# A change to a kernel

A Trainium2 kernel in raw Bass. Each change is traced through the code before it is run; then its result is given, and at the end why.

## The inputs

From the reference program:

~~~python
D_MODEL = 1024
BATCH = 1
SEQ = 2048
DEPTH = 1
DEC_BATCH = 1
DEC_SEQ = 64
PAST_LEN = 4096
CHUNK = 64
MIX_WIDTH = D_MODEL
A_WIDTH = MIX_WIDTH // 2
A_HEAD_DIM = 64
A_HEADS = A_WIDTH // A_HEAD_DIM
A_KV_HEADS = A_HEADS // 4
A_GROUP = A_HEADS // A_KV_HEADS
A_KV_WIDTH = A_KV_HEADS * A_HEAD_DIM
WINDOW = 128
WIN_CHUNKS = WINDOW // CHUNK
ROT_DIM = A_HEAD_DIM // 4
ROPE_THETA = 500000.0
M_WIDTH = MIX_WIDTH - A_WIDTH
M_HEADS = 4
M_HEAD_DIM = M_WIDTH // M_HEADS
CONV_WIDTH = 4
N_GROUPS = 4
EXPERTS_PER_GROUP = 8
N_EXPERTS = N_GROUPS * EXPERTS_PER_GROUP
TOP_K_INNER = 2
D_EXPERT = D_MODEL // 2
MOE_BLOCK = 128
EPS = 1e-6
SPLIT_SIZES = (A_WIDTH, A_KV_WIDTH, A_KV_WIDTH, 2 * M_WIDTH, M_WIDTH, M_HEADS, M_HEADS, M_WIDTH)
SPLIT_OFFSETS = tuple(int(o) for o in np.cumsum(SPLIT_SIZES)[:-1])
D_IN = sum(SPLIT_SIZES)
kernel_name = 'stream_hybrid_swa_sink_mlstm_hmoe_step'
~~~

The reference program's inputs, by name, type and shape:

~~~text
x_prompt: float32 [1, 2048, 1024]
x_sample: float32 [1, 64, 1024]
c_prompt: float32 [1, 1024]
c_sample: float32 [1, 1024]
cache_win_k: float32 [1, 1, 128, 2, 64]
cache_win_v: float32 [1, 1, 128, 2, 64]
state_conv: float32 [1, 1, 3, 1024]
state_C: float32 [1, 1, 4, 128, 128]
state_n: float32 [1, 1, 4, 128]
state_m: float32 [1, 1, 4]
w_ada: float32 [1, 1024, 6144]
b_ada: float32 [1, 6144]
g_norm_mix: float32 [1, 1024]
g_norm_ffn: float32 [1, 1024]
w_in: float32 [1, 1024, 2824]
attn_sinks: float32 [1, 8]
conv_w: float32 [1, 4, 1024]
conv_b: float32 [1, 1024]
b_igate: float32 [1, 4]
b_fgate: float32 [1, 4]
g_mhnorm: float32 [1, 512]
w_out: float32 [1, 1024, 1024]
w_router_group: float32 [1, 1024, 4]
b_router_group: float32 [1, 4]
w_router_expert: float32 [1, 1024, 32]
b_router_expert: float32 [1, 32]
w_exp_gate: float32 [1, 32, 1024, 512]
w_exp_up: float32 [1, 32, 1024, 512]
w_exp_down: float32 [1, 32, 512, 1024]
g_final: float32 [1024]
~~~

## The kernel

This version passes the check below. Parts that the changes do not touch are left out, as marked.

~~~python
from contextlib import ExitStack
import concourse.bass as bass
from concourse import mybir
F32 = mybir.dt.float32
I32 = mybir.dt.int32
U32 = mybir.dt.uint32
ALU = mybir.AluOpType
ACT = mybir.ActivationFunctionType
AX = mybir.AxisListType
P = 128
D = 1024
KT = D // P
SEQ, DEC, PAST = 2048, 64, 4096
NPT = SEQ // P
NT = NPT + 1
SAMPLE = NT - 1
# ... lines 17 to 21 left out
MH, MD = 4, 128
CW = 4
NG, EPG = 4, 8
NE = NG * EPG
# ... lines 26 to 28 left out
NB = NE * CAP
SLOTS = NB * P
TRASH = 2 * NT * P
EPS = 1e-6
# ... lines 33 to 39 stand in the diff
    def __call__(self, ins):
        self.n += 1
        ins.then_inc(self.s, 1)
        self.eng.wait_ge(self.s, self.base + self.n)
def has(t):
    return not isinstance(t, int) or 0 <= t < NT
# ... lines 46 to 63 left out
def past(v):
    return not isinstance(v, int) or v > 0
def upto(v):
    return min(v, NT) if isinstance(v, int) else v
def build(nc, a, o):
    with ExitStack() as ctx:
        def sb(name, shape, dt=F32):
            return ctx.enter_context(nc.sbuf_tensor(name, shape, dt))
        def dram(name, shape):
            return nc.dram_tensor(name, shape, F32, kind="Internal").ap()
        S, spare = {}, {}
        def sem(name):
            if name not in S:
                S[name] = ctx.enter_context(nc.semaphore(name))
            return S[name]
# ... lines 79 to 101 left out
        iotas = sb("iotas", [P, NG + 2 * NE])
# ... lines 103 to 119 left out
        xr = sb("xr", [P, D])
# ... lines 121 to 124 left out
        og = sb("og", [P, MH, MD])
# ... lines 126 to 130 left out
        smf = sm[:, :, :].rearrange("p a b -> p (a b)")
        yf = y[:, :, :].rearrange("p a b -> p (a b)")
# ... lines 133 to 135 left out
        kTs = sb("kTs", [P, P])
# ... lines 137 to 142 stand in the diff
        C_s = sb("C_sa", [P, MH, MD + 1])
        mix = sb("mix", [P, D])
        mT = sb("mT", [P, KT, P])
        num = sb("num", [P, MH, MD + 1])
# ... lines 147 to 157 left out
        nr = sb("nr", [P, 8])
# ... lines 159 to 180 left out
        xg, xT, aT, eT, yrow = xr, hT, qT, wT, mix
        f_r = [[big[:, (4 * i + j) * D:(4 * i + j + 1) * D] for j in range(4)] for i in range(2)]
        f_g = [sb("f_g0", [P, 2]), sb("f_g1", [P, 2])]
        b0 = ctx.enter_context(nc.psum_tensor("b0", [P, 512], F32))
        b1 = ctx.enter_context(nc.psum_tensor("b1", [P, 512], F32))
        b2 = ctx.enter_context(nc.psum_tensor("b2", [P, 512], F32))
        b34 = ctx.enter_context(nc.psum_tensor("b34", [P, 1024], F32))
        b56 = ctx.enter_context(nc.psum_tensor("b56", [P, 1024], F32))
        b7 = ctx.enter_context(nc.psum_tensor("b7", [P, 512], F32))
# ... lines 190 to 203 left out
        def _(sp):
# ... lines 205 to 262 left out
            def load_x(t, p):
                if isinstance(t, int) and t == 0:
                    return
                if past(t):
                    sp.wait_ge(sem("g_n1"), t)
# ... lines 268 to 270 left out
            def load_rope(t, p):
                if past(t):
                    sp.wait_ge(sem("rope_ok"), t)
                move("rope_in", rope_t[:], a["rope"][rows(t), :])
# ... lines 275 to 290 left out
            def states(t, p):
                if isinstance(t, int) and t in (NPT - 1, SAMPLE):
                    s_ = "p" if t < NPT else "s"
                    sp.wait_ge(sem("state_ok"), 1 + (t == SAMPLE))
# ... lines 295 to 297 left out
            def stores(t, p):
                sp.wait_ge(sem("h2"), t + 1)
                move("st_done", x1_d[rows(t), :], xr[:])
                move("st_done", h2_d[rows(t), :], mix[:])
                if isinstance(t, int) and t == NPT - 1:
                    modrow(row_gate, 1, 2)
# ... lines 304 to 314 stand in the diff
                if has(t - 1):
# ... lines 316 to 318 left out
            def weights(e, k):
                for j, name in enumerate(("w_g", "w_u", "w_d")):
                    src = a[name][e] if isinstance(e, int) else a[name][bass.ds(e, 1), :, :]
                    pat = "(p k) n -> p (k n)" if isinstance(e, int) else "a (p k) n -> p (a k n)"
                    move(f"we_in{k}", we[k][j], src.rearrange(pat, p=P))
            sp.wait_ge(sem("g_o"), NT)
# ... lines 325 to 374 left out
            sp.wait_ge(sem("y_out0"), 16 * (NPT // 2 + 1))
            sp.wait_ge(sem("y_out1"), 16 * (NPT // 2))
# ... lines 377 to 381 left out
        def _(pool):
            st = Steps(pool, sem("pool_step"))
            def rotate(t, p):
                pool.wait_ge(sem("rope_in"), 16 * (t + 1))
                pool.wait_ge(sem("c_q"), t + 1)
# ... lines 387 to 394 left out
                pool.tensor_tensor(qk[:, :, 0:ROT], rt[:, 0, :, :], rt[:, 1, :, :], ALU.add).then_inc(sem("rope_ok"), 1)
                if past(t):
                    pool.wait_ge(sem("g_pv1"), t)
                apart(pool)
                pool.tensor_copy(vk[p][:], qkv[:, 10:12, :]).then_inc(sem("vk_ok"), 1)
            def scatter(t, p):
# ... lines 401 to 406 left out
                st(pool.tensor_scalar(tok_s[:, 1:2], tok_s[:, 0:1], float(NT * P), 0.0, ALU.add, ALU.add))
# ... lines 408 to 410 left out
                                            tok_s[:, k:k + 1], None).then_inc(sem("scat"), 16)
# ... lines 412 to 419 stand in the diff
            pool.wait_ge(sem("idx_ok"), 1)
            pool.wait_ge(sem("cnt_ok"), 1)
            pool.wait_ge(sem("st_done"), 32 * NT)
            with pool.Fori(0, NE) as e:
# ... lines 424 to 444 left out
        def _(act):
            st = Steps(act, sem("act_step"))
            A = nc.scalar.activation
            copy = ACT.Copy
            act.preload_act_table_set("natural_log_exp_and_others")
            act.wait_ge(sem("c_in"), 16)
# ... lines 451 to 461 stand in the diff
            def evac_q(t, p):
                act.wait_ge(sem("g_q"), t + 1)
                if past(t):
                    act.wait_ge(sem("g_tk"), t)
                if past(t):
                    act.wait_ge(sem("vk_ok"), t)
                if isinstance(t, int) and t == SAMPLE:
                    act.wait_ge(sem("kv_out"), 32)
                A(qkv[:, 0:8, :].rearrange("p a b -> p (a b)"), b2[:], copy).then_inc(sem("c_q"), 1)
            def evac_kv(t, p):
                act.wait_ge(sem("g_kv"), t + 1)
                A(qkv[:, 8:12, :].rearrange("p a b -> p (a b)"), b0[:, 0:256], copy).then_inc(sem("c_kv"), 1)
            def evac_c(i, bank):
                def f(t, p):
                    act.wait_ge(sem(f"g_qk{i}"), t + 1)
                    if past(t):
                        act.wait_ge(sem("conv_ok"), t)
                    A(cT[:, 4 * i:4 * i + 4, CW - 1:], bank[:].rearrange("p (a b) -> p a b", a=4), copy)\
                        .then_inc(sem(f"c_qk{i}"), 1)
                return f
            def evac_vm(t, p):
                act.wait_ge(sem("g_vm"), t + 1)
                if past(t):
                    act.wait_ge(sem("g_delta"), t)
                A(vmo[:, :, 0:MD], b1[:].rearrange("p (a b) -> p a b", a=MH), copy).then_inc(sem("c_vm"), 1)
            def evac_o(t, p):
# ... lines 488 to 498 stand in the diff
                A(gr[:, 2, :], gr[:, 2, :], ACT.Ln, bias=one_c[0:MH, 0:1]).then_inc(sem("f_log"), 1)
                m_in = m_sa if isinstance(t, int) and t == SAMPLE else m_st[1 - p]
                act.wait_ge(sem("gate_m"), t + 1)
                A(stk[32:32 + MH, :], stk[0:MH, :], ACT.Exp, bias=g1c[:, 0:1])
                A(stk[64:64 + MH, :], gr[:, 4, :], ACT.Exp, bias=m_in[:, 0:1], scale=-1.0)
                A(stk[96:96 + MH, :], gr[:, 5, :], ACT.Exp, scale=-1.0)
                A(g1c[:, 1:2], gr[:, 4, P - 1:P], ACT.Exp, bias=m_in[:, 0:1], scale=-1.0).then_inc(sem("gate_e"), 1)
            def kr(t, p):
                act.wait_ge(sem("g_kr"), t + 1)
                act.wait_ge(sem("c_cols"), t + 1)
                if isinstance(t, int) and t == SAMPLE:
                    act.wait_ge(sem("state_out"), 48)
                for h in range(MH):
                    last = A(kw[:, h, :], b56[:, h * MD:(h + 1) * MD], copy, scale=cols[:, 32 + h:33 + h])
                last.then_inc(sem("c_kw"), 1)
            def probs(j):
                def f(t, p):
                    act.wait_ge(sem(f"smax{j}"), t + 1)
                    for g in range(G):
                        A(sm[:, g, :], sm[:, g, :], ACT.Exp, bias=at4[:, 1, g:g + 1], scale=HD ** -0.5,
                          accum_out=at4[:, 2, g:g + 1])
                    A(at4[:, 3, :], at4[:, 3, :], ACT.Exp).then_inc(sem(f"probs{j}"), 1)
                return f
            def w_exp(t, p):
                act.wait_ge(sem("w_arg"), t + 1)
                for h in range(MH):
                    last = A(wT[:, h, :], wT[:, h, :], ACT.Exp, bias=cols[:, h:h + 1])
                last.then_inc(sem("w_exp"), 1)
            def probs_t(j):
                def f(t, p):
                    act.wait_ge(sem(f"g_pt{j}"), t + 1)
                    A(pT[:, 1, :, :], b34[:, 512:1024].rearrange("p (a b) -> p a b", a=4), copy).then_inc(sem(f"c_pta{j}"), 1)
                return f
            def inter(t, p):
                act.wait_ge(sem("g_inter"), t + 1)
# ... lines 534 to 537 left out
            def mid(t, p):
                act.wait_ge(sem("c_num"), t + 1)
# ... lines 540 to 544 left out
                st(A(ml4[:, 4, :], ml4[:, 3, :], ACT.Ln, bias=eps_c[:, 0:1], scale=1.0 / MD))
                A(ml4[:, 5, :], ml4[:, 4, :], ACT.Exp, scale=-0.5).then_inc(sem("h_rs"), 1)
            def mixT(t, p):
                act.wait_ge(sem("g_mx0"), t + 1)
                A(mT[:, 0:4, :], b2[:].rearrange("p (a b) -> p a b", a=4), copy).then_inc(sem("c_mx0"), 1)
                act.wait_ge(sem("g_mx1"), t + 1)
# ... lines 551 to 563 stand in the diff
                A(rc[:, 10:11], rc[:, 9:10], ACT.Exp).then_inc(sem("e_exp"), 1)
# ... lines 565 to 605 stand in the diff
                g0 = act.value_load(cnt_i[0:1, 1, bass.ds(e, 1)], min_val=0, max_val=NB)
# ... lines 607 to 617 stand in the diff
                st(A(nr[0:n, 1:2], nr[0:n, 0:1], ACT.Ln, bias=eps_c[0:n, 0:1], scale=1.0 / D))
                A(nr[0:n, 2:3], nr[0:n, 1:2], ACT.Exp, scale=-0.5).then_inc(sem("f_rs"), 1)
            start = st.n
            with act.Fori(0, NPT // 2) as i:
# ... lines 622 to 627 left out
        def _(pe):
# ... lines 629 to 643 left out
            def norm(t, p):
# ... lines 645 to 650 stand in the diff
                    last = tr(b0[:, k * P:(k + 1) * P], smf[:, k:D:KT])
# ... lines 652 to 674 stand in the diff
                            last = mm(bank[:, c * P:(c + 1) * P], w_in[:, k, at:at + P], hT[:, k, :],
                                      start=k == 0, stop=k == KT - 1)
                    last.then_inc(sem(f"g_qk{i}"), 1)
                return f
# ... lines 679 to 684 left out
            def qk(t, p):
# ... lines 686 to 688 left out
                if past(t):
                    pe.wait_ge(sem("c_pta1"), t)
                if isinstance(t, int) and t == 0:
                    pe.wait_ge(sem("c_state"), 1)
                for g in range(G):
                    tr(b34[:, g * P:(g + 1) * P], qkv[:, 2 * g:2 * g + 2, :].rearrange("p a b -> p (a b)"))
# ... lines 695 to 710 stand in the diff
                    last = tr(b56[:, h * P:(h + 1) * P], y[:, MH + h, :])
                last.then_inc(sem("g_kr"), 1)
                for h in range(MH):
                    last = mm(b56[:, 512 + h * P:512 + (h + 1) * P], y[:, MH + h, :], y[:, h, :], start=True, stop=True)
                last.then_inc(sem("g_sc"), 1)
            def scores(j):
                def f(t, p):
                    if j == 0:
                        pe.wait_ge(sem("c_cols"), t + 1)
                    else:
                        pe.wait_ge(sem("c_inter"), t + 1)
                    kp = prev(t, p, kT, kTs)
                    r = slice(HD * j, HD * j + HD)
                    for g in range(G):
                        mm(b34[:, g * 256:g * 256 + P], qT[r, g, :], kp[r, :], start=True, stop=True)
                        last = mm(b34[:, g * 256 + P:g * 256 + 256], qT[r, g, :], kT[p][r, :], start=True, stop=True)
                    last.then_inc(sem(f"g_s{j}"), 1)
                return f
            def intra(t, p):
                pe.wait_ge(sem("c_T"), t + 1)
                pe.wait_ge(sem("c_kw"), t + 1)
# ... lines 732 to 744 stand in the diff
                    vp = prev(t, p, vk, vs)
                    for g in range(G):
                        at = j * 256 + g * HD
                        mm(b7[:, at:at + HD], pT[:, 0, g, :], vp[:, j, :], start=True, stop=False)
                        last = mm(b7[:, at:at + HD], pT[:, 1, g, :], vk[p][:, j, :], start=False, stop=True)
                    last.then_inc(sem(f"g_pv{j}"), 1)
# ... lines 751 to 759 stand in the diff
                last.then_inc(sem("g_delta"), 1)
                if isinstance(t, int) and t in (NPT - 1, SAMPLE):
                    pe.wait_ge(sem("c_delta"), t + 1)
                    for h in range(MH):
                        last = tr(b56[:, h * P:(h + 1) * P], C[:, h, 0:MD])
                    last.then_inc(sem("g_stout"), 1)
# ... lines 766 to 783 stand in the diff
                        last = mm(bank[:], mT[:, k, :], w_out[:, k, i * 512:(i + 1) * 512], start=k == 0, stop=k == KT - 1)
                    last.then_inc(sem(f"g_pr{i}"), 1)
            def route(t, p):
                pe.wait_ge(sem("h2"), t + 1)
                for i, bank in ((0, b0), (1, b1)):
                    for k in range(4):
                        last = tr(bank[:, k * P:(k + 1) * P], mix[:, 4 * i + k:D:KT])
                    last.then_inc(sem(f"g_hT{i}"), 1)
                pe.wait_ge(sem("c_hT1"), t + 1)
# ... lines 793 to 798 stand in the diff
            pe.wait_ge(sem("win_in"), 16 * KT)
            pe.wait_ge(sem("wout_in"), 16)
# ... lines 801 to 840 stand in the diff
            pe.wait_ge(sem("c_rank"), NT)
            mm(b2[:, 0:NE], ones[:], Msum[:], start=True, stop=True).then_inc(sem("g_cnt"), 1)
# ... lines 843 to 851 left out
            def expert(e, k, i):
# ... lines 853 to 860 left out
                with pe.Fori(0, n) as b:
# ... lines 862 to 868 left out
                    for j in range(FT):
                        if j >= 2:
                            pe.wait_ge(sem("a_ok"), FT * g + j - 1)
                        for q, wt in ((0, w_g), (1, w_u)):
                            bank, at = (b2, b7)[j % 2], q * P
# ... lines 874 to 887 left out
        def _(dve):
# ... lines 889 to 923 left out
            def norm(t, p):
                s_ = 1 if isinstance(t, int) and t == SAMPLE else 0
                dve.wait_ge(sem("modc_in"), 16 * 4)
                if past(t):
                    dve.wait_ge(sem("g_o"), t)
# ... lines 929 to 935 left out
            def gates_evac(t, p):
                dve.wait_ge(sem("g_gates"), t + 1)
                v.tensor_scalar(gr[:, 0, :], b0[0:MH, 0:P], b_i[:, 0:1], None, ALU.add)
                v.tensor_scalar(gr[:, 1, :], b0[0:MH, P:2 * P], b_f[:, 0:1], None, ALU.add).then_inc(sem("c_gates"), 1)
            def qk(t, p):
                dve.wait_ge(sem("g_tk"), t + 1)
                v.tensor_copy(qT[:], b34[:, 0:512].rearrange("p (a b) -> p a b", a=G))
                v.tensor_copy(kT[p][:], b34[:, 512:640]).then_inc(sem("c_tk"), 1)
            def prep(t, p):
# ... lines 945 to 952 stand in the diff
                st(last)
                for j in range(CW - 1):
                    for c in range(KT):
                        last = v.scalar_tensor_tensor(out=y[:, c, :], in0=cT[:, c, j:j + P], scalar=taps[:, j, c:c + 1],
                                                      in1=y[:, c, :], op0=ALU.mult, op1=ALU.add)
# ... lines 958 to 961 left out
                if isinstance(t, int) and t >= NPT - 1:
                    at = P if t < NPT else DEC
                    st(v.tensor_copy(hist[t == SAMPLE][:].rearrange("p j c -> p c j"), cT[:, :, at:at + CW - 1]))
# ... lines 965 to 975 stand in the diff
                dve.wait_ge(sem("c_gates"), t + 1)
                if past(t):
# ... lines 978 to 991 left out
                st(v.tensor_tensor(gr[:, 5, :], gr[:, 3, :], gr[:, 4, :], ALU.add))
                v.tensor_copy(m_st[p][:], gr[:, 5, P - 1:P])
                v.tensor_scalar(g1c[:, 0:1], gr[:, 4, P - 1:P], -1.0, None, ALU.mult).then_inc(sem("gate_m"), 1)
                if past(t):
                    dve.wait_ge(sem("mixed_h"), t)
                v.tensor_tensor(md, gr[:, 4, :].rearrange("p (a b) -> p a b", a=1).broadcast_to([MH, MH, P]),
# ... lines 998 to 1003 stand in the diff
            def softmax(j):
# ... lines 1005 to 1012 stand in the diff
                    st(v.scalar_tensor_tensor(out=at4[:, 0, :], in0=at4[:, 0, :], scalar=HD ** -0.5,
                                              in1=sinks[:, 4 * j:4 * j + 4], op0=ALU.mult, op1=ALU.max))
                    v.tensor_scalar(at4[:, 1, :], at4[:, 0, :], -1.0, None, ALU.mult)
                    v.tensor_tensor(at4[:, 3, :], sinks[:, 4 * j:4 * j + 4], at4[:, 0, :], ALU.subtract).then_inc(sem(f"smax{j}"), 1)
                return f
            def weights(t, p):
# ... lines 1019 to 1031 stand in the diff
                    dve.wait_ge(sem(f"g_pv{j}"), t + 1)
                    if j == 0:
                        if past(32 * t):
                            dve.wait_ge(sem("st_done"), 32 * t)
                        if past(t):
# ... lines 1037 to 1041 left out
            def inter(t, p):
                C = C_s if isinstance(t, int) and t == SAMPLE else C_p
                dve.wait_ge(sem("g_intra"), t + 1)
                dve.wait_ge(sem("c_inter"), t + 1)
                for i in range(2):
# ... lines 1047 to 1052 stand in the diff
                                                  op0=ALU.mult, op1=ALU.add)
                last.then_inc(sem("c_delta"), 1)
                if isinstance(t, int) and t in (NPT - 1, SAMPLE):
                    dve.wait_ge(sem("g_stout"), 1 + (t == SAMPLE))
                    if t == SAMPLE:
                        dve.wait_ge(sem("state_out"), 48)
                    v.tensor_copy(kw[:], b56[:, 0:512].rearrange("p (a b) -> p a b", a=MH)).then_inc(sem("state_ok"), 1)
            def mid(t, p):
                dve.wait_ge(sem("c_num"), t + 1)
                st(v.scalar_tensor_tensor(out=ml4[:, 0, :], in0=num[:, :, MD], scalar=-1.0, in1=num[:, :, MD],
                                          op0=ALU.mult, op1=ALU.max))
                st(v.tensor_tensor(ml4[:, 0, :], ml4[:, 0, :], cols[:, 96:96 + MH], ALU.max))
                st(v.reciprocal(ml4[:, 0, :], ml4[:, 0, :]))
# ... lines 1066 to 1074 stand in the diff
                st(v.tensor_tensor(wT[:], num[:, :, 0:MD], bc(ml4[:, 6, :], [P, MH, MD]), ALU.mult))
# ... lines 1076 to 1081 stand in the diff
                dve.wait_ge(sem("xr_in"), 16 * (t + 1))
                dve.wait_ge(sem("g_mx1"), t + 1)
                for i, bank in ((0, b1), (1, b2)):
                    h = slice(512 * i, 512 * i + 512)
                    dve.wait_ge(sem(f"g_pr{i}"), t + 1)
                    v.tensor_tensor(mix[:, h], bank[:], row_gate[:, h], ALU.mult).then_inc(sem(f"c_pr{i}"), 1)
                    dve.wait_ge(sem(f"c_pr{i}"), t + 1)
                    last = v.tensor_tensor(xr[:, h], xr[:, h], mix[:, h], ALU.add)
                last.then_inc(sem("x1_ok"), 1)
                dve.wait_ge(sem("rstd2"), t + 1)
                st(v.scalar_tensor_tensor(out=mix[:], in0=xr[:], scalar=nr[:, 6:7], in1=row_g2[:], op0=ALU.mult, op1=ALU.mult))
# ... lines 1093 to 1099 stand in the diff
                apart(dve)
# ... lines 1101 to 1104 left out
                st(v.tensor_scalar(gmk[:, 0, :], io4, rc[:, 2:3], None, ALU.is_equal))
# ... lines 1106 to 1114 left out
                v.tensor_scalar(oh[:, 0, :], io32, rc[:, 2:3], None, ALU.is_equal)
                st(v.tensor_scalar(oh[:, 1, :], io32, rc[:, 3:4], None, ALU.is_equal))
                m = v.tensor_tensor(oh[:, 2, :], oh[:, 0, :], oh[:, 1, :], ALU.add)
                if sample:
# ... lines 1119 to 1124 stand in the diff
                st(v.tensor_tensor(rc[:, 11:12], rc[:, 11:12], rc[:, 1:2], ALU.mult))
                st(v.reciprocal(rc[:, 12:13], rc[:, 11:12]))
# ... lines 1127 to 1129 left out
                v.tensor_tensor(Msum[:], Msum[:], oh[:, 2, :], ALU.add).then_inc(sem("Msum_ok"), 1)
                v.tensor_tensor(oh[:, 3, :], b2[:, 64:64 + NE], slot0, ALU.add).then_inc(sem("c_rank"), 1)
                dve.wait_ge(sem("c_rank"), t + 1)
# ... lines 1133 to 1135 left out
                if sample:
                    st(v.scalar_tensor_tensor(out=rc[:, 13:15], in0=rc[:, 13:15], scalar=padcol[:, 0:1], in1=padcol[:, 1:3],
                                              op0=ALU.mult, op1=ALU.add))
                if past(32 * t):
                    dve.wait_ge(sem("scat"), 32 * t)
                v.tensor_copy(dst[:], rc[:, 13:15]).then_inc(sem("dst_ok"), 1)
# ... lines 1142 to 1164 stand in the diff
            st(v.tensor_scalar(cnt_f[:, 0, :], b2[0:1, 0:NE], P - 1.0, None, ALU.add))
# ... lines 1166 to 1169 left out
            st(v.tensor_tensor_scan(cnt_f[:, 1, :], ones[0:1, 0:NE], cnt_f[:, 0, :], 0.0, ALU.mult, ALU.add))
# ... lines 1171 to 1179 left out
            dve.wait_ge(sem("rstd2"), NT)
            v.tensor_tensor(idx_all, smf[:, 0:NB], num_f, ALU.add).then_inc(sem("idx_ok"), 1)
# ... lines 1182 to 1184 left out
            with dve.Fori(0, NE) as e:
                n = dve.value_load(cnt_i[0:1, 0, bass.ds(e, 1)], min_val=1, max_val=CAP)
                g0 = dve.value_load(cnt_i[0:1, 1, bass.ds(e, 1)], min_val=0, max_val=NB)
                with dve.Fori(0, n) as b:
                    g = g0 + b
                    for i, bank in ((0, b0), (1, b1)):
                        dve.wait_ge(sem(f"g_x{i}"), g + 1 + i)
                        last = v.tensor_copy(xT[:, 4 * i:4 * i + 4, :], bank[:].rearrange("p (a b) -> p a b", a=4))
                    last.then_inc(sem("c_x"), 1)
                    for j in range(FT):
# ... lines 1195 to 1206 stand in the diff
                r0, r1, x1, out = (z[0:n, :] for z in f_r[k])
                gate5 = row_s2 if isinstance(t, int) and t == SAMPLE else row_gate
# ... lines 1209 to 1214 left out
                v.tensor_tensor(x1, x1, r0, ALU.add).then_inc(sem("f_x"), 1)
# ... lines 1216 to 1290 left out
~~~

## The check

Each version is built for the chip and then run in the instruction-level simulator with its race detector on. The run must end, and the outputs must be finite and agree with the reference within bounds. A version can fail by a data race, a semaphore race, a deadlock, NaN or inf, wrong values, a read of memory that it has not written, or a refusal by the build. The simulator fills memory that was never written with NaN and refuses most reads of bytes that still belong to an earlier tile.

## Change 1, to the kernel above

~~~diff
--- before.py
+++ after.py
@@ -33,7 +33,7 @@
 BIG = 1e30
 Q0, K0, C0, VM0, I0, F0, O0, DIN = 0, 512, 768, 1792, 2304, 2308, 2312, 2824
 NADA = 6 * D // 512
-STEPS = {"dve": 96, "act": 14, "pool": 6}
+STEPS = {"dve": 88, "act": 18, "pool": 6}
 class Steps:
     def __init__(self, eng, s):
         self.eng, self.s, self.base, self.n = eng, s, 0, 0
@@ -137,6 +137,7 @@
         vk = [sb("vk0", [P, NKV, HD]), sb("vk1", [P, NKV, HD])]
         vs = sb("vs", [P, NKV, HD])
         pT = sb("pT", [P, 2, 4, P])
+        pTf = pT[:, :, :, :].rearrange("p a b c -> p (a b c)")
         wT = sb("wT", [P, MH, P])
         kw = sb("kw", [P, MH, MD])
         C_p = sb("C_pr", [P, MH, MD + 1])
@@ -304,11 +305,12 @@
                     modrow(row_s2, 1, 3)
                     modrow(row_g2, 1, 4)
             def turn(t, p):
-                if has(t):
-                    load_rope(t, p)
                 if has(t - 1):
                     load_xr(t - 1, 1 - p)
                     windows(t - 1, 1 - p)
+                if has(t):
+                    load_rope(t, p)
+                if has(t - 1):
                     states(t - 1, 1 - p)
                 if has(t + 1):
                     load_x(t + 1, 1 - p)
@@ -412,8 +414,9 @@
             pool.wait_ge(sem("list_init"), 16 * 5)
             pool.wait_ge(sem("const_in"), 16 * 21)
             def turn(t, p):
-                if has(t - 1):
-                    rotate(t - 1, 1 - p)
+                if has(t):
+                    rotate(t, p)
+                if has(t - 1):
                     scatter(t - 1, 1 - p)
             walk(pool, turn, st, STEPS["pool"])
             st(pool.tensor_copy(sidx[:], sidx_f[:]))
@@ -451,11 +454,11 @@
             A(cs[:], cc[:], ACT.Exp, scale=-1.0).then_inc(sem("c_exp"), 1)
             def norm(t, p):
                 act.wait_ge(sem("x_in"), 16 * (t + 1))
-                if past(upto(t - 1)):
-                    act.wait_ge(sem("g_inter"), upto(t - 1))
                 if past(t - 1):
-                    act.wait_ge(sem("c_num"), t - 1)
-                st(A(yf, smf, ACT.Square, accum_out=nr[:, 0:1]))
+                    act.wait_ge(sem("c_delta"), t - 1)
+                if isinstance(t, int) and t - 2 == NPT - 1:
+                    act.wait_ge(sem("state_ok"), 1)
+                st(A(b56[:], smf, ACT.Square, accum_out=nr[:, 0:1]))
                 st(A(nr[:, 1:2], nr[:, 0:1], ACT.Ln, bias=eps_c[:, 0:1], scale=1.0 / D))
                 st(A(nr[:, 2:3], nr[:, 1:2], ACT.Exp, scale=-0.5))
                 A(smf, smf, copy, scale=nr[:, 2:3]).then_inc(sem("xn_ok"), 1)
@@ -488,11 +491,19 @@
                 act.wait_ge(sem("g_o"), t + 1)
                 if past(t):
                     act.wait_ge(sem("mixed_h"), t)
-                A(og[:].rearrange("p a b -> p (a b)"), b2[:], ACT.Exp, scale=-1.0).then_inc(sem("c_o"), 1)
+                A(og[:].rearrange("p a b -> p (a b)"), b7[:], ACT.Exp, scale=-1.0).then_inc(sem("c_o"), 1)
+            def sig_o(t, p):
+                act.wait_ge(sem("o_1e"), t + 1)
+                st(A(og[:], og[:], ACT.Ln))
+                A(og[:], og[:], ACT.Exp, scale=-1.0).then_inc(sem("o_sig"), 1)
             def prep(t, p):
                 act.wait_ge(sem("conv_y"), t + 1)
-                act.wait_ge(sem("g_n1"), upto(t + 2))
-                A(smf, yf, ACT.Exp, scale=-1.0).then_inc(sem("silu_e"), 1)
+                if past(t):
+                    act.wait_ge(sem("g_pv1"), t)
+                A(pTf, yf, ACT.Exp, scale=-1.0).then_inc(sem("silu_e"), 1)
+                act.wait_ge(sem("silu_1e"), t + 1)
+                st(A(pTf, pTf, ACT.Ln))
+                A(pTf, pTf, ACT.Exp, scale=-1.0).then_inc(sem("silu_s"), 1)
             def gate(t, p):
                 act.wait_ge(sem("f_neg"), t + 1)
                 st(A(gr[:, 2, :], gr[:, 2, :], ACT.Exp))
@@ -551,13 +562,17 @@
                 A(mT[:, 4:8, :], b0[:].rearrange("p (a b) -> p a b", a=4), copy).then_inc(sem("c_mx1"), 1)
             def proj(t, p):
                 act.wait_ge(sem("x1_ok"), t + 1)
-                st(A(yf, xr[:], ACT.Square, accum_out=nr[:, 4:5]))
+                act.wait_ge(sem("c_delta"), t + 1)
+                if isinstance(t, int) and t in (NPT - 1, SAMPLE):
+                    act.wait_ge(sem("state_ok"), 1 + (t == SAMPLE))
+                st(A(b56[:], xr[:], ACT.Square, accum_out=nr[:, 4:5]))
                 st(A(nr[:, 5:6], nr[:, 4:5], ACT.Ln, bias=eps_c[:, 0:1], scale=1.0 / D))
                 A(nr[:, 6:7], nr[:, 5:6], ACT.Exp, scale=-0.5).then_inc(sem("rstd2"), 1)
-            def route(t, p):
+            def route_hT(t, p):
                 for i, bank in ((0, b0), (1, b1)):
                     act.wait_ge(sem(f"g_hT{i}"), t + 1)
                     A(mT[:, 4 * i:4 * i + 4, :], bank[:].rearrange("p (a b) -> p a b", a=4), copy).then_inc(sem(f"c_hT{i}"), 1)
+            def route(t, p):
                 act.wait_ge(sem("g_max"), t + 1)
                 A(rc[:, 4:8], lg8[:, 0:NG], ACT.Exp, bias=rc[:, 0:1], accum_out=rc[:, 1:2]).then_inc(sem("g_exp"), 1)
                 act.wait_ge(sem("e_dif"), t + 1)
@@ -565,41 +580,45 @@
             act.wait_ge(sem("const_in"), 16 * 21)
             act.wait_ge(sem("init_ok"), 1)
             def turn(t, p):
+                if has(t - 1):
+                    kr(t - 1, 1 - p)
+                    w_exp(t - 1, 1 - p)
+                    probs(0)(t - 1, 1 - p)
                 if has(t):
                     evac_q(t, p)
                 if has(t - 1):
-                    prep(t - 1, 1 - p)
-                    gate(t - 1, 1 - p)
+                    probs_t(0)(t - 1, 1 - p)
                 if has(t):
                     evac_kv(t, p)
                 if has(t - 1):
-                    kr(t - 1, 1 - p)
-                if has(t):
-                    evac_c(0, b1)(t, p)
-                if has(t - 1):
-                    probs(0)(t - 1, 1 - p)
-                if has(t):
-                    evac_c(1, b2)(t, p)
-                if has(t - 1):
-                    w_exp(t - 1, 1 - p)
-                    probs_t(0)(t - 1, 1 - p)
                     inter(t - 1, 1 - p)
                     probs(1)(t - 1, 1 - p)
                     mid(t - 1, 1 - p)
                 if has(t):
+                    evac_c(0, b1)(t, p)
+                if has(t - 1):
+                    probs_t(1)(t - 1, 1 - p)
+                if has(t):
+                    evac_c(1, b2)(t, p)
                     evac_vm(t, p)
                 if has(t - 1):
-                    probs_t(1)(t - 1, 1 - p)
-                if has(t):
-                    evac_o(t, p)
+                    mixT(t - 1, 1 - p)
                 if has(t + 1):
                     norm(t + 1, 1 - p)
-                if has(t - 1):
-                    mixT(t - 1, 1 - p)
+                if has(t):
+                    prep(t, p)
+                if has(t - 1):
                     proj(t - 1, 1 - p)
+                if has(t):
+                    gate(t, p)
+                    evac_o(t, p)
+                    sig_o(t, p)
+                if has(t - 1):
+                    route_hT(t - 1, 1 - p)
                     route(t - 1, 1 - p)
             norm(0, 0)
             walk(act, turn, st, STEPS["act"])
+            act.preload_act_table_set("silu_and_others")
             act.wait_ge(sem("cnt_ok"), 1)
             with act.Fori(0, NE) as e:
                 n = act.value_load(cnt_i[0:1, 0, bass.ds(e, 1)], min_val=1, max_val=CAP)
@@ -607,11 +626,11 @@
                 with act.Fori(0, n) as b:
                     for j in range(FT):
                         act.wait_ge(sem("gu"), FT * (g0 + b) + j + 1)
-                        A(eT[:, j, :], (b2, b7)[j % 2][:, 0:P], ACT.Exp, scale=-1.0)\
-                            .then_inc(sem("ge"), 1)
+                        A(eT[:, j, :], (b2, b7)[j % 2][:, 0:P], ACT.Silu).then_inc(sem("ge"), 1)
                     act.wait_ge(sem("dn"), g0 + b + 1)
                     act.wait_ge(sem("row_st"), 16 * (g0 + b + 1))
                     A(yrow[:], b56[:], copy).then_inc(sem("ye"), 1)
+            act.preload_act_table_set("natural_log_exp_and_others")
             def last_norm(t, k, n=P):
                 act.wait_ge(sem("f_x"), t + 1)
                 st(A(f_r[k][3][0:n, :], f_r[k][2][0:n, :], ACT.Square, accum_out=nr[0:n, 0:1]))
@@ -645,6 +664,8 @@
                 pe.wait_ge(sem("xn_ok"), t + 1)
                 if past(t):
                     pe.wait_ge(sem("c_gates"), t)
+                if past(t - 1):
+                    pe.wait_ge(sem("c_hT0"), t - 1)
                 if isinstance(t, int) and t == 0:
                     pe.wait_ge(sem("ada_row"), NADA)
                 for k in range(4):
@@ -652,23 +673,23 @@
                 last.then_inc(sem("g_n0"), 1)
                 if past(t):
                     pe.wait_ge(sem("c_vm"), t)
+                if past(t - 1):
+                    pe.wait_ge(sem("c_hT1"), t - 1)
                 for k in range(4):
                     last = tr(b1[:, k * P:(k + 1) * P], smf[:, 4 + k:D:KT])
                 last.then_inc(sem("g_n1"), 1)
-            def rowgroup(name, bank, c0, n, free, extra=0):
+            def rowgroup(name, bank, c0, n, free, back):
                 def f(t, p):
                     pe.wait_ge(sem("c_n1"), t + 1)
-                    if past(t - 1) or not extra:
-                        pe.wait_ge(sem(free), t - 1 if extra else t + 1)
+                    if past(t + 1 - back):
+                        pe.wait_ge(sem(free), t + 1 - back)
                     for k in range(KT):
                         last = mm(bank[:, 0:n], hT[:, k, :], w_in[:, k, c0:c0 + n], start=k == 0, stop=k == KT - 1)
                     last.then_inc(sem(name), 1)
                 return f
-            def colgroup(i, bank, free, extra):
+            def colgroup(i, bank, free):
                 def f(t, p):
-                    pe.wait_ge(sem("c_n1"), t + 1)
-                    if past(t - 1) or not extra:
-                        pe.wait_ge(sem(free), t - 1 if extra else t + 1)
+                    pe.wait_ge(sem(free), t + 1)
                     for c in range(4):
                         for k in range(KT):
                             at = C0 + (4 * i + c) * P
@@ -695,16 +716,16 @@
                 tr(b34[:, 512:640], qkv[:, 8:10, :].rearrange("p a b -> p (a b)")).then_inc(sem("g_tk"), 1)
             def gate(t, p):
                 pe.wait_ge(sem("diag_ok"), t + 1)
-                if past(t):
-                    pe.wait_ge(sem("att1"), t)
+                pe.wait_ge(sem("c_o"), t + 1)
                 mm(b7[:], negones[:], md, start=True, stop=True).then_inc(sem("g_negm"), 1)
                 pe.wait_ge(sem("stk_ok"), t + 1)
                 tr(b34[:, 640:768], stk[:])
                 mm(b34[:, 768:768 + MH], ones[0:MH, :], dd[:], start=True, stop=True).then_inc(sem("g_cols"), 1)
             def kr(t, p):
                 pe.wait_ge(sem("silu_y"), t + 1)
-                if past(t):
-                    pe.wait_ge(sem("c_delta"), t)
+                pe.wait_ge(sem("xn_ok"), upto(t + 2))
+                if past(t):
+                    pe.wait_ge(sem("rstd2"), t)
                 if isinstance(t, int) and t == SAMPLE:
                     pe.wait_ge(sem("state_ok"), 1)
                 for h in range(MH):
@@ -732,13 +753,16 @@
                 for h in range(MH):
                     last = mm(head2(b56, h), wT[:, h, :], vmo[:, h, :], start=True, stop=True)
                 last.then_inc(sem("g_intra"), 1)
-            def pv(j):
+            def turned(j):
                 def f(t, p):
                     pe.wait_ge(sem(f"probs{j}"), t + 1)
                     for half in range(2):
                         for g in range(G):
                             last = tr(b34[:, half * 512 + g * P:half * 512 + (g + 1) * P], sm[:, g, half * P:(half + 1) * P])
                     last.then_inc(sem(f"g_pt{j}"), 1)
+                return f
+            def pv(j):
+                def f(t, p):
                     pe.wait_ge(sem(f"c_ptd{j}"), t + 1)
                     pe.wait_ge(sem(f"c_pta{j}"), t + 1)
                     pe.wait_ge(sem("vk_ok"), t + 1)
@@ -751,9 +775,15 @@
                 return f
             def inter(t, p):
                 C = C_s if isinstance(t, int) and t == SAMPLE else C_p
+                if past(t):
+                    pe.wait_ge(sem("c_delta"), t)
+                pe.wait_ge(sem("c_ptd0"), t + 1)
+                pe.wait_ge(sem("c_pta0"), t + 1)
                 for h in range(MH):
                     last = mm(head2(b34, h), y[:, h, :], C[:, h, :], start=True, stop=True)
                 last.then_inc(sem("g_inter"), 1)
+            def delta(t, p):
+                C = C_s if isinstance(t, int) and t == SAMPLE else C_p
                 pe.wait_ge(sem("c_num"), t + 1)
                 for h in range(MH):
                     last = mm(head2(b56, h), kw[:, h, :], vmo[:, h, :], start=True, stop=True)
@@ -766,18 +796,16 @@
             def mixT(t, p):
                 pe.wait_ge(sem("mixed_h"), t + 1)
                 pe.wait_ge(sem("att1"), t + 1)
-                pe.wait_ge(sem("c_o"), upto(t + 2))
+                pe.wait_ge(sem("c_qk1"), upto(t + 2))
                 for k in range(4):
                     last = tr(b2[:, k * P:(k + 1) * P], mix[:, k:D:KT])
                 last.then_inc(sem("g_mx0"), 1)
-                pe.wait_ge(sem("c_n0"), upto(t + 3))
                 pe.wait_ge(sem("c_gates"), upto(t + 2))
                 for k in range(4):
                     last = tr(b0[:, k * P:(k + 1) * P], mix[:, 4 + k:D:KT])
                 last.then_inc(sem("g_mx1"), 1)
             def proj(t, p):
                 pe.wait_ge(sem("c_mx1"), t + 1)
-                pe.wait_ge(sem("c_n1"), upto(t + 3))
                 pe.wait_ge(sem("c_vm"), upto(t + 2))
                 for i, bank in ((0, b1), (1, b2)):
                     for k in range(KT):
@@ -793,6 +821,7 @@
                 for k in range(KT):
                     last = mm(b2[:, 0:NG + NE], mT[:, k, :], w_r[:, k, :], start=k == 0, stop=k == KT - 1)
                 last.then_inc(sem("g_lg"), 1)
+            def rank(t, p):
                 pe.wait_ge(sem("M_ok"), t + 1)
                 mm(b2[:, 64:64 + NE], lower[:], oh[:, 2, :], start=True, stop=False)
                 mm(b2[:, 64:64 + NE], ones[:], Msum[:], start=False, stop=True).then_inc(sem("g_rank"), 1)
@@ -801,40 +830,45 @@
             def turn(t, p):
                 if has(t - 1):
                     qk(t - 1, 1 - p)
-                if has(t):
-                    rowgroup("g_q", b2, Q0, 512, "c_rank", 1)(t, p)
-                if has(t - 1):
                     gate(t - 1, 1 - p)
-                if has(t):
-                    rowgroup("g_kv", b0, K0, 256, "c_hT0", 1)(t, p)
-                if has(t - 1):
                     kr(t - 1, 1 - p)
-                if has(t):
-                    colgroup(0, b1, "c_hT1", 1)(t, p)
-                if has(t - 1):
                     scores(0)(t - 1, 1 - p)
                 if has(t):
-                    colgroup(1, b2, "c_q", 0)(t, p)
+                    rowgroup("g_q", b2, Q0, 512, "c_rank", 2)(t, p)
                 if has(t - 1):
                     intra(t - 1, 1 - p)
+                    turned(0)(t - 1, 1 - p)
+                if has(t):
+                    rowgroup("g_kv", b0, K0, 256, "c_n0", 0)(t, p)
+                if has(t - 1):
                     pv(0)(t - 1, 1 - p)
                     inter(t - 1, 1 - p)
                 if has(t):
                     gates(t, p)
                 if has(t - 1):
                     scores(1)(t - 1, 1 - p)
-                if has(t):
-                    rowgroup("g_vm", b1, VM0, 512, "c_qk0")(t, p)
+                    delta(t - 1, 1 - p)
+                if has(t):
+                    colgroup(0, b1, "c_n1")(t, p)
+                if has(t - 1):
+                    turned(1)(t - 1, 1 - p)
+                if has(t):
+                    colgroup(1, b2, "c_q")(t, p)
                 if has(t - 1):
                     pv(1)(t - 1, 1 - p)
                 if has(t):
-                    rowgroup("g_o", b2, O0, 512, "c_qk1")(t, p)
+                    rowgroup("g_vm", b1, VM0, 512, "c_qk0", 0)(t, p)
+                if has(t - 1):
+                    mixT(t - 1, 1 - p)
+                    proj(t - 1, 1 - p)
+                if has(t):
+                    rowgroup("g_o", b7, O0, 512, "att1", 1)(t, p)
+                if has(t - 1):
+                    route(t - 1, 1 - p)
                 if has(t + 1):
                     norm(t + 1, 1 - p)
                 if has(t - 1):
-                    mixT(t - 1, 1 - p)
-                    proj(t - 1, 1 - p)
-                    route(t - 1, 1 - p)
+                    rank(t - 1, 1 - p)
             norm(0, 0)
             walk(pe, turn)
             pe.wait_ge(sem("Msum_ok"), NT)
@@ -945,8 +979,7 @@
                 dve.wait_ge(sem("c_qk0"), t + 1)
                 dve.wait_ge(sem("c_qk1"), t + 1)
                 if past(t):
-                    dve.wait_ge(sem("rstd2"), t)
-                dve.wait_ge(sem("xn_ok"), upto(t + 2))
+                    dve.wait_ge(sem("g_inter"), t)
                 for c in range(KT):
                     last = v.tensor_scalar(y[:, c, :], cT[:, c, CW - 1:CW - 1 + P], taps[:, CW - 1, c:c + 1],
                                            taps[:, CW, c:c + 1], ALU.mult, ALU.add)
@@ -965,11 +998,12 @@
                 new = hist_in[:].rearrange("p j c -> p c j") if isinstance(t, int) and t == NPT - 1 else cT[:, :, P:P + CW - 1]
                 v.tensor_copy(cT[:, :, 0:CW - 1], new).then_inc(sem("conv_ok"), 1)
                 dve.wait_ge(sem("silu_e"), t + 1)
-                st(v.tensor_scalar(smf, smf, 1.0, None, ALU.add))
-                st(v.reciprocal(smf, smf))
-                v.scalar_tensor_tensor(out=yf[:, 0:512], in0=yf[:, 0:512], scalar=MD ** -0.5, in1=smf[:, 0:512],
+                v.tensor_scalar(pTf, pTf, 1e18, 1.0, ALU.min, ALU.add).then_inc(sem("silu_1e"), 1)
+            def silu(t, p):
+                dve.wait_ge(sem("silu_s"), t + 1)
+                v.scalar_tensor_tensor(out=yf[:, 0:512], in0=yf[:, 0:512], scalar=MD ** -0.5, in1=pTf[:, 0:512],
                                        op0=ALU.mult, op1=ALU.mult)
-                v.tensor_tensor(yf[:, 512:1024], yf[:, 512:1024], smf[:, 512:1024], ALU.mult).then_inc(sem("silu_y"), 1)
+                v.tensor_tensor(yf[:, 512:1024], yf[:, 512:1024], pTf[:, 512:1024], ALU.mult).then_inc(sem("silu_y"), 1)
             def gate(t, p):
                 sample = isinstance(t, int) and t == SAMPLE
                 m_in = m_sa if sample else m_st[1 - p]
@@ -998,6 +1032,7 @@
                                 bc(ident[0:MH, 0:MH], [MH, MH, P]), ALU.mult).then_inc(sem("diag_ok"), 1)
                 dve.wait_ge(sem("gate_e"), t + 1)
                 v.tensor_scalar(dd[:], ident[0:MH, 0:MH], g1c[:, 1:2], None, ALU.mult).then_inc(sem("stk_ok"), 1)
+            def columns(t, p):
                 dve.wait_ge(sem("g_cols"), t + 1)
                 v.tensor_copy(cols[:], b34[:, 640:768])
                 v.tensor_copy(dec[:], b34[:, 768:768 + MH]).then_inc(sem("c_cols"), 1)
@@ -1005,8 +1040,7 @@
                 def f(t, p):
                     m = (0 if t == 0 else 2 if t == SAMPLE else 1) if isinstance(t, int) else 1
                     dve.wait_ge(sem(f"g_s{j}"), t + 1)
-                    if j == 1:
-                        dve.wait_ge(sem("g_pt0"), t + 1)
+                    dve.wait_ge(sem("g_pt0" if j else "g_n1"), t + 1 if j else upto(t + 2))
                     st(v.tensor_tensor(sm[:], b34[:].rearrange("p (a b) -> p a b", a=4),
                                        amask[:, m:m + 1, :].broadcast_to([P, 4, 2 * P]), ALU.add))
                     st(v.tensor_reduce(at4[:, 0, :], sm[:], AX.X, ALU.max))
@@ -1019,13 +1053,17 @@
                 dve.wait_ge(sem("g_negm"), t + 1)
                 v.tensor_tensor(wT[:], b7[:].rearrange("p (a b) -> p a b", a=MH),
                                 cmask[:].rearrange("p (a b) -> p a b", a=1).broadcast_to([P, MH, P]), ALU.add).then_inc(sem("w_arg"), 1)
+            def weights2(t, p):
                 dve.wait_ge(sem("w_exp"), t + 1)
                 dve.wait_ge(sem("g_sc"), t + 1)
                 v.tensor_tensor(wT[:], b56[:, 512:1024].rearrange("p (a b) -> p a b", a=MH), wT[:], ALU.mult).then_inc(sem("c_T"), 1)
-            def attend(j):
+            def turned(j):
                 def f(t, p):
                     dve.wait_ge(sem(f"g_pt{j}"), t + 1)
                     v.tensor_copy(pT[:, 0, :, :], b34[:, 0:512].rearrange("p (a b) -> p a b", a=4)).then_inc(sem(f"c_ptd{j}"), 1)
+                return f
+            def attend(j):
+                def f(t, p):
                     dve.wait_ge(sem(f"probs{j}"), t + 1)
                     st(v.tensor_tensor(at4[:, 4, :], at4[:, 2, :], at4[:, 3, :], ALU.add))
                     st(v.reciprocal(at4[:, 4, :], at4[:, 4, :]))
@@ -1047,6 +1085,8 @@
                     part = num[:, 2 * i:2 * i + 2, :]
                     last = v.tensor_tensor(part, b56[:, 512 * i:512 * i + 2 * (MD + 1)].rearrange("p (a b) -> p a b", a=2), part, ALU.add)
                 last.then_inc(sem("c_num"), 1)
+            def delta(t, p):
+                C = C_s if isinstance(t, int) and t == SAMPLE else C_p
                 dve.wait_ge(sem("g_delta"), t + 1)
                 for h in range(MH):
                     last = v.scalar_tensor_tensor(out=C[:, h, :], in0=C[:, h, :], scalar=dec[:, h:h + 1], in1=head2(b56, h),
@@ -1066,9 +1106,7 @@
                 st(v.tensor_tensor(ml4[:, 1, :], ml4[:, 0, :], ml4[:, 0, :], ALU.mult))
                 dve.wait_ge(sem("h_sq"), t + 1)
                 v.tensor_tensor(ml4[:, 3, :], ml4[:, 1, :], ml4[:, 2, :], ALU.mult).then_inc(sem("h_ms"), 1)
-                dve.wait_ge(sem("c_o"), t + 1)
-                st(v.tensor_scalar(og[:], og[:], 1.0, None, ALU.add))
-                st(v.reciprocal(og[:], og[:]))
+                dve.wait_ge(sem("o_sig"), t + 1)
                 v.tensor_tensor(og[:], og[:], g_mh[:], ALU.mult)
                 dve.wait_ge(sem("h_rs"), t + 1)
                 st(v.tensor_tensor(ml4[:, 6, :], ml4[:, 5, :], ml4[:, 0, :], ALU.mult))
@@ -1076,6 +1114,9 @@
                 if past(32 * t):
                     dve.wait_ge(sem("st_done"), 32 * t)
                 v.tensor_tensor(mix[:, 512:1024].rearrange("p (a b) -> p a b", a=MH), wT[:], og[:], ALU.mult).then_inc(sem("mixed_h"), 1)
+            def out_gate(t, p):
+                dve.wait_ge(sem("c_o"), t + 1)
+                v.tensor_scalar(og[:], og[:], 1e18, 1.0, ALU.min, ALU.add).then_inc(sem("o_1e"), 1)
             def proj(t, p):
                 sample = isinstance(t, int) and t == SAMPLE
                 dve.wait_ge(sem("rows_in"), 16 * (6 if sample else 3))
@@ -1093,7 +1134,7 @@
                 v.tensor_tensor(mix[:], mix[:], row_s2[:], ALU.add).then_inc(sem("h2"), 1)
             def route(t, p):
                 sample = isinstance(t, int) and t == SAMPLE
-                io4, io32, slot0 = iotas[:, 0:NG], iotas[:, NG:NG + NE], iotas[:, NG + NE:]
+                io4, io32 = iotas[:, 0:NG], iotas[:, NG:NG + NE]
                 dve.wait_ge(sem("g_lg"), t + 1)
                 v.tensor_tensor(lg8[:, 0:NG], b2[:, 0:NG], b_r[:, 0:NG], ALU.add)
                 st(v.tensor_tensor(le[:], b2[:, NG:NG + NE], b_r[:, NG:NG + NE], ALU.add))
@@ -1119,6 +1160,9 @@
                     st(m)
                     m = v.tensor_scalar(oh[:, 2, :], oh[:, 2, :], padcol[:, 0:1], None, ALU.mult)
                 m.then_inc(sem("M_ok"), 1)
+            def rank(t, p):
+                sample = isinstance(t, int) and t == SAMPLE
+                slot0 = iotas[:, NG + NE:]
                 dve.wait_ge(sem("g_exp"), t + 1)
                 dve.wait_ge(sem("e_exp"), t + 1)
                 st(v.tensor_scalar(rc[:, 11:12], rc[:, 10:11], 1.0, None, ALU.add))
@@ -1142,23 +1186,35 @@
             def turn(t, p):
                 if has(t - 1):
                     qk(t - 1, 1 - p)
-                    prep(t - 1, 1 - p)
-                    gate(t - 1, 1 - p)
+                    columns(t - 1, 1 - p)
+                    weights(t - 1, 1 - p)
                     softmax(0)(t - 1, 1 - p)
-                    weights(t - 1, 1 - p)
+                    weights2(t - 1, 1 - p)
+                    turned(0)(t - 1, 1 - p)
                     attend(0)(t - 1, 1 - p)
                     inter(t - 1, 1 - p)
                 if has(t):
                     gates_evac(t, p)
                 if has(t - 1):
                     softmax(1)(t - 1, 1 - p)
+                    delta(t - 1, 1 - p)
                     mid(t - 1, 1 - p)
+                    turned(1)(t - 1, 1 - p)
                     attend(1)(t - 1, 1 - p)
+                if has(t):
+                    prep(t, p)
+                if has(t - 1):
+                    proj(t - 1, 1 - p)
+                if has(t):
+                    gate(t, p)
+                    silu(t, p)
+                    out_gate(t, p)
+                if has(t - 1):
+                    route(t - 1, 1 - p)
                 if has(t + 1):
                     norm(t + 1, 1 - p)
                 if has(t - 1):
-                    proj(t - 1, 1 - p)
-                    route(t - 1, 1 - p)
+                    rank(t - 1, 1 - p)
             norm(0, 0)
             walk(dve, turn, st, STEPS["dve"])
             dve.wait_ge(sem("g_cnt"), 1)
@@ -1195,12 +1251,6 @@
                         bank = (b2, b7)[j % 2]
                         q = FT * g + j
                         dve.wait_ge(sem("ge"), q + 1)
-                        v.tensor_scalar(eT[:, j, :], eT[:, j, :], 1.0, None, ALU.add).then_inc(sem("s_one"), 1)
-                        dve.wait_ge(sem("s_one"), q + 1)
-                        v.reciprocal(eT[:, j, :], eT[:, j, :]).then_inc(sem("s_rec"), 1)
-                        dve.wait_ge(sem("s_rec"), q + 1)
-                        v.tensor_tensor(eT[:, j, :], bank[:, 0:P], eT[:, j, :], ALU.mult).then_inc(sem("s_silu"), 1)
-                        dve.wait_ge(sem("s_silu"), q + 1)
                         v.tensor_tensor(aT[:, j, :], bank[:, P:2 * P], eT[:, j, :], ALU.mult).then_inc(sem("a_ok"), 1)
             dve.wait_ge(sem("rows4_in"), 48)
             def last_rows(t, k, half, n=P):
~~~

### Trace

1. The hunks in order.
- STEPS: dve 96→88, act 14→18, pool 6.
- `pTf`: a flat view of `pT`, [P,1024].
- SP turn: `load_rope(t)` moves behind `load_xr`/`windows(t-1)`.
- Pool turn: `rotate` runs for t instead of t-1.
- ACT norm and proj: Square scratch moves from `yf` to bank pair `b56`; waits become `c_delta`/`state_ok`.
- ACT evac_o: source `b2` becomes `b7`. New `sig_o` (`o_1e`, `o_sig`). prep uses `pTf` (`silu_1e`, `silu_s`).
- ACT turn reordered, route split, experts use Silu, two table preloads.
- PE: norm gains `c_hT0/1`; rowgroup takes `back`; gate waits `c_o`; kr waits `xn_ok`, `rstd2`; pv, inter and route are split; turn reordered.
- DVE: prep, gate, silu and out_gate run for t; columns, weights2, turned, delta and rank are split off; the expert sigmoid chain is removed.

2. STEPS. DVE loses `st` on add and reciprocal in prep, and the same pair in mid: 4 per turn. 96−88 = 8 fits two turns per trip. ACT: norm 3, gate 1, mid 1, proj 2 = 7 per turn (14); prep and `sig_o` add 2, giving 9 (18). Pool keeps the same two functions. The counts agree.

3. Peeling: `prep(t)` tests `t >= NPT - 1` on an int, so turn 15 must be unrolled. DVE `norm(t+1)` already tests `t == SAMPLE`, which needs turn 15 as an int. The body of walk is left out, but that need is old.

4. `b56` as ACT scratch. In turn t, `norm(t+1)` waits `c_delta` ≥ t, so DVE has finished reading delta(t-1). The next PE write, kr(t) in turn t+1, waits `xn_ok` ≥ t+2 (norm(t+1) done) and `rstd2` ≥ t (proj(t-1) done). At turn 16 no norm(17) exists; proj(15) waits `state_ok` 1, after the state transpose is copied. SAMPLE waits `state_ok` 2. Closed for the loop. Any set-up use of `b56` before norm(0) would be in lines left out.

5. `sm`: does softmax(0)(t-1) overwrite normalized x before PE transposes it? It waits `g_n1` ≥ upto(t+1), which covers norm(t). At t-1 = 16 the bound is 17. Closed.

6. `pTf`: ACT prep(t) waits `g_pv1` ≥ t, so pv(1)(t-1) has read `pT`. DVE silu(t) reads it before softmax(0)(t) in DVE order; `probs0`, `g_pt0` and then the next `pT` writes follow that. `y` is rewritten after `g_inter` ≥ t, and PE issues kr and g_sc ahead of inter. Closed. The clamp at 1e18 keeps Ln's argument finite.

7. `b0`, `b1`, `b2`. norm(t+1) in `b0` waits `c_gates` t+1 and `c_hT0` t; g_kv(t+1) waits `c_n0` t+2. `b1` runs n1 → `c_n1` → qk0 → `c_qk0` → vm → `c_vm` → proj, with `h2` ahead of route. `b2`: g_q(t) waits `c_rank` t-1; colgroup(1) waits `c_q`; mixT waits `c_qk1` t+1; rank waits `M_ok`, behind the logit reads. Closed.

8. `b7`: g_o(t) waits `att1` ≥ t, gate(t) waits `c_o` t+1, and pv(0) follows intra's `c_T`, which lies behind DVE's `w_arg` read. Closed. `og` goes evac_o → `c_o` → `o_1e` → `o_sig` → mid, and the next evac_o waits `mixed_h`.

9. `b34`, taken slowly. Banks: columns 0:512 and 512:1024. PE qk writes `b34[:, 512:640]` and signals `g_tk`. DVE qk then does `v.tensor_copy(qT[:], b34[:, 0:512]...)` and `v.tensor_copy(kT[p][:], b34[:, 512:640])`, signalling `c_tk`. PE gate next issues `tr(b34[:, 640:768], stk[:])` into that same second bank.
Before the change, `stk_ok` ≥ t+1 came from DVE gate(t), which stood behind DVE qk(t) and prep(t) in one turn, so the `kT` read was finished.
Now DVE gate(t) runs in turn t, while qk(t) runs in turn t+1. What else makes PE wait for the copy?

10. PE gate's waits are `diag_ok`, `c_o` and `stk_ok`, all at t+1. For tile 0, `diag_ok` and `stk_ok` come from DVE gate(0) in turn 0, and `c_o` from ACT evac_o(0) in turn 0. All three can stand at 1 before PE raises `g_tk` in turn 1. No `c_tk` wait lies between `g_tk` and the transpose, and the left-out lines of PE qk come before `g_tk`. The first wait that covers the copy is `c_cols` in scores(0), later on PE. A middle tile, say 8, has the same shape, as has tile 16.

11. Can they overlap in time? After `g_tk` DVE copies 512 columns, roughly (120+512)/0.96 ≈ 660 ns, then 128 more. PE meanwhile runs one 512-column matmul into `b7`, then the transpose and the `dd` matmul into the second bank of `b34`. These come at about the time of the `kT` copy. Nothing orders them. The columns are disjoint (512:640 against 640:772), but the Trainium skill's PSUM page says TensorE writing and VectorE reading one bank in one quadrant collide even at disjoint columns, with wrong data for the reader. This suspicion does not close.

12. Later `b34` uses: scores(0) waits `c_cols`; turned(0) waits `probs0`; inter waits `c_ptd0` and `c_pta0`; scores(1) waits `c_inter`; turned(1) waits `probs1`. All closed.

13. Carry-over buffers. `stk` and `dd` for t are rewritten after DVE columns(t-1) waited `g_cols`. `md` is rewritten after weights(t-1) waited `g_negm`. `cols` and `dec` are rewritten after delta and mid of the tile before. `vk[p]` waits `g_pv1` ≥ t. evac_q(t) waits `vk_ok` ≥ t, from rotate(t-1) in turn t-1. C is read after `c_delta` ≥ t. All closed.

14. Deadlock trace of turn 1. PE qk, gate, kr and scores(0) feed DVE columns, weights and softmax(0), and ACT kr, w_exp and probs(0). evac_q releases `c_q`. `c_T` and `c_kw` release intra; `probs0` releases turned(0); evac_kv precedes inter on ACT. DVE gates_evac meets PE gates before scores(1). prep's `silu_1e` precedes DVE proj, and ACT proj follows prep. ACT sig_o needs out_gate, ahead of DVE route; route_hT then frees PE. rotate(1) needs `g_pv1` ≥ 1, raised in the same turn. No cycle.

15. Experts: ACT writes `eT` by Silu and signals `ge`; DVE multiplies the other half of the bank and signals `a_ok`, the same signal PE waits on. All waits on the removed `s_*` semaphores go with them. Whether the set name "silu_and_others" is accepted cannot be read here.

16. Weighing: the only open fault is in `b34`'s second bank, between PE gate and DVE's `kT` copy, unordered for every tile from 0. The doubt is whether the detector works by bank or only by bytes, since the columns are disjoint; by bytes it would pass. Forecast: a data race, as a PSUM bank conflict.

Verdict before the run: it fails with a data race (chance of passing: 36 in 100).

### Result

The version failed with a data race.

~~~text
PsumBankConflict: PSUM bank conflict (core 0): DVE READ(b34) and the earlier PE WRITE(b34) both use PSUM bank 4, partitions 0-31, and nothing orders them: the earlier instruction is PE instruction #236 and engine DVE is only synchronized with PE instructions through #234.
Prior Instruction I-2037 :  PE Matmult wait:S[stk_ok]>=1 out=[dt.float32@b34_set+640:[[1024, 128], [1, 128]]] in=[dt.float32@ident_set:[[128, 128], [1, 128]], dt.float32@stk_set:[[128, 128], [1, 128]]] start_tensor_calc=True stop_tensor_calc=True is_transpose=True tile_size=(128, 128) tile_position=(0, 0) 
Current Instruction I-4378 : DVE TensorCopy out=[dt.float32@kT0_set:[[128, 128], [1, 128]]] in=[dt.float32@b34_set+512:[[1024, 128], [1, 128]]]  update:S[c_tk]++1
~~~

## Trying a fix

Steps 9 to 11 found this fault: PE #236 is the `stk` transpose into `b34` column 640, DVE's read is the `kT0` copy from column 512, both in bank 4. PE must wait for `c_tk` before that transpose; `b7`'s matmul may precede it.

~~~diff
--- before.py
+++ after.py
@@ -720,4 +720,5 @@
                 mm(b7[:], negones[:], md, start=True, stop=True).then_inc(sem("g_negm"), 1)
                 pe.wait_ge(sem("stk_ok"), t + 1)
+                pe.wait_ge(sem("c_tk"), t + 1)
                 tr(b34[:, 640:768], stk[:])
                 mm(b34[:, 768:768 + MH], ones[0:MH, :], dd[:], start=True, stop=True).then_inc(sem("g_cols"), 1)
~~~

`c_tk` rises once per tile, on the `kT` copy itself, so count t + 1 orders both DVE reads before both writes to bank 4. DVE runs `qk` first in the turn and needs only `g_tk`, already raised by PE, so no cycle arises and no `st` count changes. The remaining risk is a hidden conflict in left-out lines, the acceptance of `silu_and_others`, or the numerical bounds. Chance of passing: 77 in 100.

The patched version passed the check.

The pass confirms that the added `c_tk` wait closes the reported conflict; the patched version was not run on a chip. It cures the fault and keeps the whole change. The wait also covers the `qT` copy from the other bank, because DVE makes that copy first. It gives up overlap of the `kT` copy with the `stk` transpose. The wait could also stand before the `b7` matmul, at the price of more overlap.

## Why change 1 failed

The deciding rule comes from the message and from the Trainium skill's PSUM page: a TensorE write and a VectorE read in one bank and quadrant collide at any columns. Before the change, DVE `gate` stood behind DVE `qk` in one turn, so `stk_ok` implied the finished copy. A chip is exposed too; that page reports error 1004 and wrong data for the reader when the accesses overlap. Not run on a chip.

The trace in hindsight. Steps 9 and 10 decided it, and they hold. The result settles the doubt in steps 11 and 16: the check reports a conflict by bank and partitions even where the columns are disjoint. The numbers of step 11 hold: (120+512)/0.96 is about 658 ns, and 768+4 gives 772; its timing is an estimate.

Steps 2 and 3 lean on the left-out body of walk, step 2 also on left-out lines of ACT `mid`; step 4 leaves any set-up use of `b56` open. Step 15's doubt about "silu_and_others" is settled: the patched version keeps that line and passes. The run showed no second fault.

To carry over. When a producer is moved a turn ahead in a software pipeline, list what its semaphore used to imply through queue order, and for each waiter check that some order still covers the other engine's earlier reads and writes of the same bytes and, in PSUM, of the same bank and quadrant, even at disjoint columns.
